# A change to a kernel

A Trainium2 kernel in Tile. Each change is traced through the code before it is run; then its result is given, and at the end why.

## The inputs

From the reference program:

~~~python
D_MODEL = 1024
BATCH = 1
SEQ = 512
DEPTH = 1
EPS = 1e-6
A_HEAD_DIM = 64
A_HEADS_PER_GROUP = 4
A_GROUPS = ((128, 1), (512, 4), (2048, 16))
A_HEADS = A_HEADS_PER_GROUP * len(A_GROUPS)
A_WIDTH = A_HEADS * A_HEAD_DIM
A_OUT = A_HEADS_PER_GROUP * A_HEAD_DIM
A_ROT_DIM = A_HEAD_DIM // 4
A_ROPE_THETA = 500000.0
B_HEADS = 8
B_NOPE = 64
B_ROPE = 32
B_QK = B_NOPE + B_ROPE
B_V = 64
B_Q_RANK = 512
B_KV_RANK = 256
B_ROPE_THETA = 10000.0
B_BLOCK = 128
B_OUT = B_HEADS * B_V
D_FF = 4 * D_MODEL
IN_A = 3 * A_WIDTH
IN_B = B_Q_RANK + B_KV_RANK + B_ROPE
IN_G = 2 * D_MODEL
IN_TOTAL = IN_A + IN_B + IN_G
CHUNK = 64
Q_BLOCK = 128
NEG_BIG = -1e30
EXP_CLIP = 60.0
D_MIX = D_MODEL
N_MIXERS = 4
GROUP_W = D_MIX // N_MIXERS
S5_CH = 16
S5_GROUPS = GROUP_W // S5_CH
S5_STATE = 64
S5_DT_MIN = 1e-3
S5_DT_MAX = 1e-1
HG_HEADS = 4
HG_DH = GROUP_W // HG_HEADS
FOX_HEADS = 4
FOX_DH = GROUP_W // FOX_HEADS
ML_HEADS = 4
ML_DH = GROUP_W // ML_HEADS
ML_CONV = 4
F32 = jnp.float32
def setup_inputs(seed=0):
    out = dict(first_inputs(seed))
    for name, value in second_inputs(seed + 1).items():
        if name != "x":
            out[name + "_2"] = value
    return out
def setup_inputs(seed=0):
    import zlib
    import numpy as np
    out = dict(_drawn_inputs(seed))
    spreads = {}
    factors = {'b_gate': 7.981,
     's5_lambda_re_2': 64.0,
     's5_c_re_2': 2.726,
     'mix_gain_2': 5.301,
     'ln_mix_pre_2': 3.481,
     'ln_mix_post_2': 4.694,
     'ln_ffn_pre_2': 4.369,
     'ln_ffn_post_2': 22.994,
     's5_b_re_2': 2.791,
     's5_b_im_2': 2.947,
     's5_c_im_2': 5.696}
    for name, (base, spread) in spreads.items():
        noise = np.random.default_rng([zlib.crc32(name.encode()), seed]).standard_normal(out[name].shape)
        drawn = base * np.exp(spread * noise) if base else spread * noise
        out[name] = jnp.asarray(drawn.astype(out[name].dtype))
    for name, factor in factors.items():
        out[name] = (out[name] * factor).astype(out[name].dtype)
    return out
~~~

## The kernel

This version passes the check below. Parts that the changes do not touch are left out, as marked.

~~~python
import math
from contextlib import ExitStack, contextmanager
import numpy as np
import concourse.bass as bass
import concourse.tile as tile
from concourse import mybir
from concourse._compat import with_exitstack
F32 = mybir.dt.float32
F32R = mybir.dt.float32r
BF16 = mybir.dt.bfloat16
U32 = mybir.dt.uint32
I32 = mybir.dt.int32
AF = mybir.ActivationFunctionType
OP = mybir.AluOpType
AX = mybir.AxisListType
D = 1024
T = 512
# ... lines 18 to 24 left out
def _units():
    u = {}
    qkv = {"q": 0, "k": 768, "v": 1536}
    def rows(k0, n):
        return [128 * (k0 + i) for i in range(n)]
    for g in range(3):
        for nm in ("q", "k", "v"):
            c = list(range(qkv[nm] + 256 * g, qkv[nm] + 256 * g + 256))
            if nm == "v" and g == 0:
                c += list(range(3072, 3104))
            for h, (k0, n) in enumerate(TMK[len(c)]):
# ... lines 36 to 46 stand in the diff
        u["oa", q] = ("w_o_a", rows(0, 2), list(range(512 * q, 512 * q + 512)))
    for q in range(4):
        u["ob", q] = ("w_o_b", rows(0, 4), list(range(256 * q, 256 * q + 256)))
    for m in range(8):
        u["out", m] = ("w_out", rows(0, 8), list(range(128 * m, 128 * m + 128)))
    for m in range(32):
        u["ff1", m] = ("w_ff1", rows(0, 8), list(range(128 * m, 128 * m + 128)))
    for m in range(8):
        for g, n in enumerate(FF1):
            u["ff2", m, g] = ("w_ff2", rows(sum(FF1[:g]), n), list(range(128 * m, 128 * m + 128)))
    for nm, c0 in (("s5u", 0), ("hq", 256), ("hf", 512), ("fq", 1280), ("fk", 1536), ("mq", 2052), ("mk", 2308)):
        for m in range(2):
            u[nm, m] = ("w_in_2", rows(0, 8), list(range(c0 + 128 * m, c0 + 128 * m + 128)))
    for nm, c0 in (("hi", 768), ("hg", 1024), ("fv", 1792), ("mv", 2564), ("mo", 2820)):
# ... lines 61 to 63 left out
        for h, (k0, n) in enumerate(TMK[len(c)]):
# ... lines 65 to 74 left out
UNITS = _units()
# ... lines 76 to 81 left out
PV = {}
# ... lines 83 to 149 left out
        c0 = c[0]
# ... lines 151 to 178 left out
def program(ctx: ExitStack, tc: tile.TileContext, A, out):
    nc = tc.nc
    PE, ACT, DVE, POOL = nc.tensor, nc.scalar, nc.vector, nc.gpsimd
    GLOBAL = {"xs": 16, "h": 8, "g": 18}
    WB = (3, 5)
    HEAD, TAIL = 3, 3
    cp = ctx.enter_context(tc.tile_pool(name="cst", bufs=1))
    wpool = ctx.enter_context(tc.tile_pool(name="w", bufs=1))
    gpool = ctx.enter_context(tc.tile_pool(name="glob", bufs=1))
    psum = ctx.enter_context(tc.tile_pool(name="ps", bufs=1, space=bass.MemoryType.PSUM))
    dram = ctx.enter_context(tc.tile_pool(name="scr", bufs=1, space=bass.MemoryType.DRAM))
# ... lines 190 to 192 left out
    def phase(name, **bufs):
        with ExitStack() as st:
            CTX.bufs = bufs
            for a, n in (("cp", "c"), ("sp", "s"), ("up", "u")):
                setattr(CTX, a, st.enter_context(tc.tile_pool(name=f"{n}_{name}", bufs=1, reuse_waits="tile")))
            yield
    def u(nm="u", dt=F32, tag="u"):
        if tag in GLOBAL:
            return gpool.tile([128, 512], dt, name=nm, tag=tag, bufs=GLOBAL[tag])
        return CTX.up.tile([128, 512], dt, name=nm, tag=tag, bufs=CTX.bufs[tag])
    def acc():
        return psum.tile([128, 512], F32, name="acc", tag="acc", bufs=4)
    def mps():
        return psum.tile([128, 512], F32, name="mps", tag="mps", bufs=2)
    def ops():
        return psum.tile([128, 512], F32, name="ops", tag="ops", bufs=2)
    def small(n, nm="s", bufs=8, p=128):
        return CTX.sp.tile([p, n], F32, name=nm, tag=f"s{nm}", bufs=bufs)
# ... lines 211 to 217 left out
    ident, ones, tri = (cv(n) for n in ("ident", "ones", "tri"))
    identb = cp.tile([128, 128], BF16, name="identb")
    def pvc(k, i=0, n=1):
        o, _ = PV[k]
        return pv[:, o + i:o + i + n]
# ... lines 223 to 243 left out
    def wunit(*key):
        return wload([key[0] if len(key) == 1 else key])[0]
    def ktiles(units, col=0, n=128):
        return [(hi[:, k, col:col + n], lo[:, k, col:col + n]) for hi, lo in units for k in range(hi.shape[1])]
    def wtile(keys, eng=DVE):
        return ktiles([wload([key], eng=eng)[0] for key in keys])
    def wrows(nm, n, eng=DVE):
        return ktiles([wload([(nm, h)], eng=eng)[0] for h in range(len(TMK[n]))], 0, n)
    def mm3(ps, w, x, first, last):
        PE.matmul(ps, lhsT=w[0], rhs=x[0], start=first, stop=False)
        PE.matmul(ps, lhsT=w[0], rhs=x[1], start=False, stop=False)
        PE.matmul(ps, lhsT=w[1], rhs=x[0], start=False, stop=last)
    def split(src, scale=None, tag="u", nm="sp"):
        hi, lo = u(nm + "h", F32R, tag=tag), u(nm + "l", F32R, tag=tag)
        if scale is None:
            ACT.copy(hi, src)
            DVE.tensor_tensor(lo, src, hi.bitcast(F32), op=OP.subtract)
        else:
            ACT.activation(hi, src, AF.Copy, scale=scale)
            DVE.scalar_tensor_tensor(lo, src, scale, hi.bitcast(F32), op0=OP.mult, op1=OP.subtract)
        return hi, lo
    def last_pe():
        return next(i for i in reversed(nc.cur_bb.bb.instructions) if i.engine == mybir.EngineType.PE)
    ALL = slice(0, T)
    HALF = (slice(0, 256), slice(256, 512))
    def lin(ps, w, xs, ts=ALL, ks=None):
        n = len(xs)
        for k in ks or range(n):
            mm3(ps, w[k], (xs[k][0][:, ts], xs[k][1][:, ts]), k == 0, k == n - 1)
    def lin_fm(xs, keys, eng=DVE):
        ps = acc()
        lin(ps, wtile(keys, eng), xs)
        return ps
    @contextmanager
    def in_order(engine):
        ins = nc.cur_bb.bb.instructions
        mark = ins[-1]
        yield
        start = next(k for k in reversed(range(len(ins))) if ins[k] is mark) + 1
        prev = None
        for i in [i for i in ins[start:] if i.engine == engine]:
            if prev is not None:
                tc.add_manual_dep(i, prev.name, mybir.DependencyInfo(
                    mybir.DependencyClass.NoSync, mybir.DependencyReason.DATA), reason="in order")
            prev = i
# ... lines 289 to 297 left out
    def layer(ms, keys, xs, sink, first=0, carry=None, last=0, post=None, nxt=None, early=0, late=None):
# ... lines 299 to 330 left out
        for i, m in enumerate(body):
# ... lines 332 to 334 left out
            else:
                ps = lin_fm(xs, keys(m), POOL if head and i < 2 else DVE)
            sink(m, ps, ALL)
        if tail:
            ws = {m: wtile(keys(m)) for m in tail}
            for m in tail:
                ps = acc()[:, 0:256]
                lin(ps, ws[m], xs, HALF[0])
                sink(m, ps, HALF[0])
            pss = {m: acc()[:, 0:256] for m in tail}
            woven([mm(pss[m], ws[m], k, HALF[1]) for m in tail for k in range(n)],
                  {3: lambda: post.sums(HALF[0]), 13: lambda: post.spread(HALF[0])})
# ... lines 347 to 352 stand in the diff
            wh, wl = w[k]
            xh, xl = pick(xs[k][0]), pick(xs[k][1])
            mm3(ps, (xh, xl), (wh[:, c0:c0 + n], wl[:, c0:c0 + n]), k == 0, k == K - 1)
    class SumSq:
        def __init__(self):
            self.t, self.seen, self.extra = None, set(), {}
        def add(self, src, ts=ALL, eng=None, keep=False):
            if self.t is None:
                self.t = gpool.tile([128, 512], F32, name="ss", tag="ss", bufs=3)
            n = (ts.start, ts.stop)
            if n == (0, T):
# ... lines 364 to 373 left out
                s = gpool.tile([128, 256], F32, name="sq", tag="sq", bufs=4)
# ... lines 375 to 400 left out
        DVE.tensor_scalar(t.bitcast(I32), xh.bitcast(I32), 1, None, op0=OP.logical_shift_right)
        DVE.tensor_scalar(dst.bitcast(I32), t.bitcast(I32), -1.0, 1597463007.0, op0=OP.mult, op1=OP.add)
        DVE.tensor_scalar(xh, xh, -0.5, None, op0=OP.mult)
        for _ in range(3):
# ... lines 405 to 407 left out
    def spread(r, n=4):
        ps = mps()
        for i in range(n):
            PE.matmul(ps[:, 128 * i:128 * i + 128], lhsT=r[:, i:i + 1].to_broadcast([128, 128]), rhs=ident,
                      start=True, stop=True)
        return ps
    class Post:
        def __init__(self, gk, old, new, pre=None):
            self.gk, self.old, self.new, self.pre, self.ss = gk, old, new, pre, SumSq()
            self.ys = [u("y", tag="h") for _ in range(8)]
        def sink(self, m, ps, ts, part=None):
# ... lines 419 to 424 left out
        def sums(self, ts):
            j0, n = ts.start // 128, (ts.stop - ts.start) // 128
# ... lines 427 to 437 left out
        def spread(self, ts):
            self.R = spread(self.r, 2)[:, 0:256]
# ... lines 440 to 462 left out
    class Pre:
        def __init__(self, gk):
            self.gk, self.ss = gk, SumSq()
            self.xs = [(u("xh", F32R, tag="xs"), u("xl", F32R, tag="xs")) for _ in range(KD)]
            self.r = cp.tile([128, 4], F32, name=f"r_{gk}")
            self.R = None
# ... lines 469 to 471 left out
        def low(self, h, k, ts):
            hi, lo = self.xs[k]
            DVE.scalar_tensor_tensor(lo[:, ts], h[:, ts], pvc(self.gk, k), hi.bitcast(F32)[:, ts],
                                     op0=OP.mult, op1=OP.subtract)
        def rows(self):
            self.R = u("R")
        def sums(self, ts):
            rsq(self.r[:, ts.start // 128:ts.stop // 128], self.ss.sums(ts=ts), D)
        def spread(self, ts):
            ACT.copy(self.R[:, ts], spread(self.r[:, ts.start // 128:ts.stop // 128], 2)[:, 0:256])
    def rope(X, tab, rot, eng):
        m, h = X.shape[0:2]
        half = rot // 2
        t = small(256, "rope", 2)[0:m]
        t1 = t[:, 0:h * rot].rearrange("p (h r) -> p h r", h=h)
        t2 = t[:, h * rot:2 * h * rot].rearrange("p (h r) -> p h r", h=h)
        b = lambda a: a[:, None, :].to_broadcast([m, h, a.shape[1]])
        eng.tensor_tensor(t1, X, b(tab[:, 0:rot]), op=OP.mult)
        eng.tensor_tensor(t2[:, :, 0:half], X[:, :, half:rot], b(tab[:, rot:rot + half]), op=OP.mult)
        eng.tensor_tensor(t2[:, :, half:rot], X[:, :, 0:half], b(tab[:, rot + half:2 * rot]), op=OP.mult)
        eng.tensor_tensor(X, t1, t2, op=OP.add)
    def tokpick(g, j):
        if g == 0:
            return lambda a: a[:, 128 * j:128 * j + 128]
        return lambda a: a[:, j:T:4]
    def mix1(new):
        H = [u("H", tag="h") for _ in range(KD)]
        ropes = CTX.cp.tile([128, nm_ - nr], F32, name="ropes")
        maskb = CTX.cp.tile([128, 768], BF16, name="maskb")
        def rp(k, i, n):
            o = COFF[k][0] - nr + i * n
            return ropes[:, o:o + n]
        xs = []
# ... lines 505 to 519 left out
        zs, ssz = [], [SumSq(), SumSq()]
# ... lines 521 to 530 left out
        def shpick(b):
            lo, hi = max(128 * b - 64, 0), min(128 * b + 64, T)
            return lambda a: a[:, lo:hi]
        picks = [tokpick(g, j) for g in range(2) for j in range(4)] + [shpick(b) for b in range(5)]
        rps = ssx.sums(picks)
        r_tm = CTX.cp.tile([128, 13], F32, name="r_tm")
# ... lines 537 to 539 left out
        RX = u("RX")
        ACT.copy(RX, spread(r_tm))
        zps = mps()
        for c in range(2):
            for j in range(4):
                PE.matmul(zps[:, 4 * c + j:4 * c + j + 1], lhsT=ssz[c].t[:, 128 * j:128 * j + 128],
                          rhs=ones[:, 0:1], start=True, stop=True)
        rho = CTX.cp.tile([128, 8], F32, name="rho")
        r2 = small(4, "r2", 1)
        DVE.tensor_tensor(r2, r_tm[:, 0:4], r_tm[:, 0:4], op=OP.mult)
        for c in range(2):
            q = rho[:, 4 * c:4 * c + 4]
# ... lines 552 to 803 stand in the diff
                ua = wunit("oa", m // 4)
            if m % 2 == 0:
                ub = wunit("ob", m // 2)
            pa, pb = acc(), acc()
            lin(pa, ktiles([ua], 128 * (m % 4)), OA)
            lin(pb, ktiles([ub], 128 * (m % 2)), OB)
            ta, tb = gates[m], gates[8 + m]
            DVE.scalar_tensor_tensor(ta, ta, 1.0, pa, op0=OP.add, op1=OP.mult)
            DVE.scalar_tensor_tensor(tb, tb, 1.0, pb, op0=OP.add, op1=OP.mult)
            POOL.tensor_tensor(ta, ta, tb, op=OP.add)
            mix.append(split(ta, 0.5, tag="g", nm="mx"))
        po = Post("norm_mix_post", A["xT"], new)
# ... lines 816 to 821 stand in the diff
        part = add_part(post)
        for g, n in enumerate(sizes):
            ms = list(range(n0, n0 + n))
            todo = [x for m in ms[lead:] for x in tiles(m)]
            layer(todo, lambda key: [key], xs, sink, first=0 if g else HEAD, carry=carry)
            lead = 1 if g + 1 < len(sizes) else 0
            layer([x for m in range(n0 + n, n0 + n + lead) for x in tiles(m)], lambda key: [key], xs, sink)
# ... lines 829 to 831 left out
            layer(list(range(8)), lambda m: [down(m, g)], [hid[m] for m in ms],
# ... lines 833 to 844 left out
    def ffn1(carry, old, new, between):
# ... lines 846 to 848 left out
        def sink(key, ps, ts):
# ... lines 850 to 852 left out
            hi, lo = (t[:, ts] for t in hid[m])
# ... lines 854 to 862 left out
        po = Post("norm_mlp_post", old, new, r2)
# ... lines 864 to 874 left out
    class S5:
# ... lines 876 to 944 left out
        def maps(self, hb):
# ... lines 946 to 991 left out
            ks = u("ks", tag="s5")
# ... lines 993 to 995 left out
            od, _ = P2OFF["d"]
# ... lines 997 to 1001 left out
            tv = self.TM[hb].rearrange("p (b x) -> p b x", b=4)
# ... lines 1003 to 1005 left out
        def tables(self):
# ... lines 1007 to 1017 left out
            for s_ in range(7):
                n = 1 << s_
                for hb in range(2):
                    src = [f(self.CT[c][hb])[:, :, 0:n] for c in range(2)]
                    dst = [f(self.CT[c][hb])[:, :, n:2 * n] for c in range(2)]
# ... lines 1023 to 1027 left out
    def mix2(carry, old, new, s5):
# ... lines 1029 to 1043 left out
        xs, rt, RX = pre.xs, pre.r, pre.R
# ... lines 1045 to 1051 left out
        DVE.tensor_scalar(rh, rt, 0.5, None, op0=OP.mult)
        with in_order(mybir.EngineType.PE):
            Y, NC = mixers2(xs, rt, rh, RX, first, s5, p2, pc, wglu, causal, hm, one256)
        po, nxt = Post("ln_mix_post_2", old, new), Pre("ln_ffn_pre_2")
# ... lines 1056 to 1058 left out
    def mixers2(xs, rt, rh, RX, first, s5, p2, pc, wglu, causal, hm, one256):
        def fm(nm, m, sink, eng=DVE):
            w, ps = wtile([(nm, m)], eng), acc()
            lin(ps, w, xs, ks=range(0, 4))
            yield
            lin(ps, w, xs, ks=range(4, 8))
            sink(m, ps)
            yield
        def tm(nm, sink, n=256, eng=DVE):
            us = wrows(nm, n, eng)
            for j in range(4):
                ps = acc()
# ... lines 1071 to 1083 stand in the diff
            return [i for i in ins[k + 1:] if i.engine == engine and i.opcode == "Activation"]
        def last(engine):
            return next(i for i in reversed(nc.cur_bb.bb.instructions) if i.engine == engine)
        def two(nm, tag="u"):
            ts = [u(nm, tag=tag), u(nm, tag=tag)]
            return ts, [ts[j // 2][:, 256 * (j % 2):256 * (j % 2) + 256] for j in range(4)]
        f4 = lambda a: a.rearrange("p (b c) -> p b c", b=4)
        hsl = lambda h: slice(64 * h, 64 * h + 64)
        ACTE = mybir.EngineType.Activation
        mark = last(ACTE)
# ... lines 1094 to 1100 left out
        def s5_in(hb):
# ... lines 1102 to 1108 left out
            C, S = s5.CT[0][hb], s5.CT[1][hb]
# ... lines 1110 to 1122 left out
            X = [u("s5x") for _ in range(2)]
# ... lines 1124 to 1208 left out
                end = CTX.sp.tile([128, 4], F32, name="end", tag="end", bufs=3)[:, 0:n]
# ... lines 1210 to 1215 left out
        G = CTX.cp.tile([128, 4, 12], F32, name="G")
        _, HV = two("hv", "g")
# ... lines 1218 to 1417 left out
        class Headnorm:
            def __init__(self, O, mul, extra, gi, nm):
                self.O, self.mul, self.extra, self.gi = O, mul, extra, gi
                self.res = [(u(nm + "h", F32R), u(nm + "l", F32R)) for _ in range(2)]
            def part(self, i):
                O = self.O[i]
# ... lines 1424 to 1548 left out
        cm = gates_2b()
# ... lines 1550 to 1552 left out
        po = [ops(), ops()]
# ... lines 1554 to 1576 left out
        HO, _ = two("ho", "h")
# ... lines 1578 to 1588 left out
        MO, _ = two("mo")
# ... lines 1590 to 1615 left out
        items = [(i, h) for i in range(4) for h in range(4)]
        P, PT, cpo, cfl = {}, {}, {}, {}
# ... lines 1618 to 1635 left out
    def ffn2(carry, old, new):
        pre = carry[1]
        pre.rows()
        R = pre.R
# ... lines 1640 to 1656 left out
        po = Post("ln_ffn_post_2", old, new, pre.r)
        groups(FF2, lambda m: [("gate", m), ("up", m)], pre.xs, sink, carry, lambda m, g: ("down", m, g), hid, po, None)
# ... lines 1659 to 1684 left out
~~~

## The check

Each version is built for the chip and then run in the instruction-level simulator with its race detector on. The run must end, and the outputs must be finite and agree with the reference within bounds. A version can fail by a data race, a semaphore race, a deadlock, NaN or inf, wrong values, a read of memory that it has not written, or a refusal by the build. The simulator fills memory that was never written with NaN and refuses most reads of bytes that still belong to an earlier tile. Tile gives a tile its slot at its first write; tiles of one tag take their slots in the order in which the code first writes them, while other ready work may be reordered; a deadlock over slots is found when the kernel is built.

## Change 1, to the kernel above

~~~diff
--- before.py
+++ after.py
@@ -36,11 +36,12 @@
                 u[f"A{nm}{g}", h] = ("w_in", rows(k0, n), c)
     for m in range(6):
         u["Bz", m] = ("w_in", rows(0, 8), list(range(2304 + 128 * m, 2432 + 128 * m)))
-    for hh in range(2):
-        for h in range(2):
-            u["uq", hh, h] = ("mla_w_uq", rows(2 * h, 2), list(range(384 * hh, 384 * hh + 384)))
-    for hh in range(2):
-        u["ukv", hh] = ("mla_w_ukv", rows(0, 2), list(range(512 * hh, 512 * hh + 512)))
+    heads = lambda hs, w, c0, n: [w * h + c0 + i for h in hs for i in range(n)]
+    u["uqr"] = ("mla_w_uq", rows(0, 4), heads(range(8), 96, 64, 32))
+    u["uv"] = ("mla_w_ukv", rows(0, 2), heads(range(8), 128, 64, 64))
+    for p in range(4):
+        u["uq", p] = ("mla_w_uq", rows(0, 4), heads((2 * p, 2 * p + 1), 96, 0, 64))
+        u["uk", p] = ("mla_w_ukv", rows(0, 2), heads((2 * p, 2 * p + 1), 128, 0, 64))
     for m in range(16):
         u["G", m] = ("w_in", rows(0, 8), list(range(3104 + 128 * m, 3232 + 128 * m)))
     for q in range(2):
@@ -347,6 +348,20 @@
             for m in tail:
                 sink(m, pss[m], HALF[1])
             post.apply(HALF[0], nxt)
+    class Fill:
+        def __init__(self):
+            self.plan, self.later = [], None
+        def __call__(self, n=1):
+            for _ in range(n):
+                f, self.later = self.later, None
+                while self.plan:
+                    self.later = next(self.plan[0], 0)
+                    if self.later != 0:
+                        break
+                    self.later = None
+                    self.plan.pop(0)
+                if f is not None:
+                    f()
     def lin_tm(ps, xs, pick, w, c0, n):
         K = len(xs)
         for k in range(K):
@@ -552,252 +567,8 @@
             DVE.tensor_tensor(q, zps[:, 4 * c:4 * c + 4], r2, op=OP.mult)
             rsq(q, q, (512, 256)[c])
             DVE.tensor_tensor(q, q, r_tm[:, 0:4], op=OP.mult)
-        OG = {}
-        scr = dram.tile([3, T, 8], F32, name="scr")
-        kpeT = u("kpeT")[0:32]
-        def proj_v(g):
-            us = wrows(f"Av{g}", 288 if g == 0 else 256)
-            nt = 5 if g == 0 else 4
-            n = 288 if g == 0 else 256
-            V = []
-            for j in range(nt):
-                ps = acc()
-                m = 64 if g == 0 and j in (0, 4) else 128
-                lin_tm(ps[0:m, 0:n], xs, shpick(j) if g == 0 else tokpick(g, j), us, 0, n)
-                if j % 2 == 0:
-                    vt = u("va", tag="g")
-                v = vt[:, 256 * (j % 2):256 * (j % 2) + 256]
-                rc = 8 + j if g == 0 else 4 + j
-                ACT.activation(v[0:m], ps[0:m, 0:256], AF.Copy, scale=r_tm[0:m, rc:rc + 1])
-                if g == 0:
-                    kp = small(32, "kp", 2)
-                    ACT.activation(kp[0:m], ps[0:m, 256:288], AF.Copy, scale=r_tm[0:m, rc:rc + 1])
-                    rope(kp[0:m, None, :], rp("ropeS", j, 64)[0:m], 32, POOL)
-                    tp = mps()
-                    PE.transpose(tp[0:32, 0:m], kp[0:m], ident[0:m, 0:m])
-                    t0 = max(128 * j - 64, 0)
-                    ACT.copy(kpeT[:, t0:t0 + m], tp[0:32, 0:m])
-                V.append(v)
-            return V
-        def proj_qk(g, nm):
-            us = wrows(f"A{nm}{g}", 256)
-            res = [u(f"{nm}T", tag="g"), u(f"{nm}T", tag="g")]
-            for jp in range(2):
-                tp = mps()
-                tpv = tp.rearrange("p (a j t) -> p a j t", a=2, j=2)
-                for jj in range(2):
-                    j = 2 * jp + jj
-                    ps = acc()
-                    lin_tm(ps[:, 0:256], xs, tokpick(g, j), us, 0, 256)
-                    if jj == 0:
-                        tt = u("tm")
-                    t = tt[:, 256 * jj:256 * jj + 256]
-                    ACT.activation(t, ps[:, 0:256], AF.Copy, scale=r_tm[:, 4 * (g > 0) + j:4 * (g > 0) + j + 1])
-                    rope(t.rearrange("p (h d) -> p h d", h=4)[:, :, 0:16], rp("ropeA", 4 * (g > 0) + j, 32), 16, POOL)
-                    for a in range(2):
-                        PE.transpose(tpv[:, a, jj, :], t[:, 128 * a:128 * a + 128], ident)
-                for a in range(2):
-                    dst = res[a][:, 256 * jp:256 * jp + 256]
-                    (ACT.copy if a == 0 else DVE.tensor_copy)(dst, tpv[:, a].rearrange("p j t -> p (j t)"))
-            return res
-        def attn_a(g, QT, KT, V):
-            st = small(32, "st", 3)
-            stv = st.rearrange("p (j e) -> p j e", j=4)
-            OG[g] = [u("og", tag="h"), u("og", tag="h")]
-            def blocks(j):
-                if g:
-                    return [(128 * j, 128, V[j])]
-                lo, hi = max(128 * j - 64, 0), min(128 * j + 192, T)
-                mid = 128 * j + 64
-                return [(lo, mid - lo, V[j]), (mid, hi - mid, V[j + 1])]
-            step = 1 if g == 0 else 2
-            for j0 in range(0, 4, step):
-                js = range(j0, j0 + step)
-                nb = len(blocks(j0))
-                W = sum(x[1] for x in blocks(j0))
-                mo = 256 * min(j0, 1) if g == 0 else 512 + 128 * (g - 1)
-                po = ops()
-                pov = po[:, 0:256 * step].rearrange("p (a j t) -> p a j t", a=2, j=step)
-                for e in range(2):
-                    rr = slice(64 * e, 64 * e + 64)
-                    S = acc()
-                    P = u("P")
-                    tp = mps()
-                    PT = u("PT")
-                    Sv, Pv = (x.rearrange("p (j a k) -> p j a k", j=step, a=2)[:, :, :, 0:W] for x in (S, P))
-                    tpv, PTv = (x.rearrange("p (j a b q) -> p j a b q", j=step, a=2, b=nb) for x in (tp, PT))
-                    for jj, j in enumerate(js):
-                        k0 = blocks(j)[0][0]
-                        for a in range(2):
-                            PE.matmul(Sv[:, jj, a], lhsT=QT[a][rr, 128 * j:128 * j + 128],
-                                      rhs=KT[a][rr, k0:k0 + W], start=True, stop=False)
-                            PE.matmul(Sv[:, jj, a], lhsT=identb, rhs=maskb[:, mo:mo + W], start=False, stop=True)
-                    nm = stv[:, j0:j0 + step, e:4:2]
-                    DVE.tensor_reduce(nm, Sv, axis=AX.X, op=OP.max)
-                    DVE.tensor_scalar(nm, nm, -0.125, None, op0=OP.mult)
-                    for jj, j in enumerate(js):
-                        for a in range(2):
-                            h = 2 * a + e
-                            ACT.activation(Pv[:, jj, a], Sv[:, jj, a], AF.Exp, scale=0.125,
-                                           bias=stv[:, j, h:h + 1], accum_out=stv[:, j, 4 + h:5 + h])
-                    for jj, j in enumerate(js):
-                        for a in range(2):
-                            for b, (c0, w, _) in enumerate(blocks(j)):
-                                o = c0 - blocks(j)[0][0]
-                                PE.transpose(tpv[0:w, jj, a, b], Pv[:, jj, a, o:o + w], ident)
-                    cpy = DVE.tensor_copy if e == 0 else ACT.copy
-                    if W == 128 * nb:
-                        cpy(PT, tp)
-                    else:
-                        for b, (c0, w, _) in enumerate(blocks(j0)):
-                            cpy(PTv[0:w, 0, :, b], tpv[0:w, 0, :, b])
-                    for jj, j in enumerate(js):
-                        for a in range(2):
-                            h = 2 * a + e
-                            for b, (c0, w, vt) in enumerate(blocks(j)):
-                                PE.matmul(pov[rr, a, jj], lhsT=vt[0:w, 64 * h:64 * h + 64],
-                                          rhs=PTv[0:w, jj, a, b], start=(b == 0), stop=(b == nb - 1))
-                for a in range(2):
-                    dst = OG[g][a]
-                    if g == 0:
-                        dst = dst[:, None, 128 * j0:128 * j0 + 128]
-                    else:
-                        dst = dst.rearrange("p (t j) -> p j t", j=4)[:, j0:j0 + step, :]
-                    (ACT.copy if a == 0 else DVE.tensor_copy)(dst, pov[:, a])
-            pat = "(j p) e -> p j e" if g == 0 else "(p j) e -> p j e"
-            nc.sync.dma_start(out=scr[g].rearrange(pat, j=4), in_=stv)
-        def combine_a():
-            sn = small(96, "sn", 1)
-            snv = sn.rearrange("p (g i e) -> p g i e", g=3, i=4)
-            for g in range(3):
-                nc.sync.dma_start(out=snv[:, g], in_=scr[g].rearrange("(i p) e -> p i e", p=128))
-            M = small(16, "cm", 1)
-            Mv = M.rearrange("p (i h) -> p i h", i=4)
-            w = small(48, "cw", 1)
-            wv = w.rearrange("p (g i h) -> p g i h", g=3, i=4)
-            w2 = small(48, "cw2", 1)
-            w2v = w2.rearrange("p (g i h) -> p g i h", g=3, i=4)
-            DVE.tensor_tensor(Mv, snv[:, 0, :, 0:4], snv[:, 1, :, 0:4], op=OP.min)
-            DVE.tensor_tensor(Mv, Mv, snv[:, 2, :, 0:4], op=OP.min)
-            for g in range(3):
-                DVE.tensor_tensor(wv[:, g], Mv, snv[:, g, :, 0:4], op=OP.subtract)
-            ACT.activation(w, w, AF.Exp)
-            for g in range(3):
-                DVE.tensor_tensor(w2v[:, g], wv[:, g], snv[:, g, :, 4:8], op=OP.mult)
-            DVE.tensor_tensor(Mv, w2v[:, 0], w2v[:, 1], op=OP.add)
-            DVE.tensor_tensor(Mv, Mv, w2v[:, 2], op=OP.add)
-            DVE.reciprocal(M, M)
-            for g in range(3):
-                DVE.tensor_tensor(wv[:, g], wv[:, g], Mv, op=OP.mult)
-            for a in range(2):
-                for g in range(3):
-                    ps = mps()
-                    for i in range(4):
-                        for e in range(2):
-                            h = 2 * a + e
-                            PE.matmul(ps[64 * e:64 * e + 64, 128 * i:128 * i + 128],
-                                      lhsT=wv[:, g, i, h:h + 1].to_broadcast([128, 64]),
-                                      rhs=ident, start=True, stop=True)
-                    DVE.tensor_tensor(OG[g][a], ps, OG[g][a], op=OP.mult)
-                    if g:
-                        POOL.tensor_tensor(OG[0][a], OG[0][a], OG[g][a], op=OP.add)
-        sB = 96 ** -0.5
-        def proj_b(hh):
-            uq = ktiles([wunit("uq", hh, h) for h in range(2)], 0, 384)
-            qT = [u("qT", tag="g") for _ in range(4)]
-            kT = [u("kT", tag="g") for _ in range(4)]
-            Vb = []
-            for j in range(4):
-                ps = acc()
-                lin_tm(ps[:, 0:384], zs[0:4], tokpick(0, j), uq, 0, 384)
-                t = u("tmb")[:, 0:384]
-                ACT.activation(t, ps[:, 0:384], AF.Copy, scale=rho[:, j:j + 1])
-                tv = t.rearrange("p (h d) -> p h d", h=4)
-                rope(tv[:, :, 64:96], rp("ropeB", j, 64), 32, DVE)
-                tp = mps()
-                for h in range(4):
-                    PE.transpose(tp[0:96, 128 * h:128 * h + 128], tv[:, h, :], ident)
-                for h in range(4):
-                    (ACT.copy if h % 2 else DVE.tensor_copy)(qT[h][0:96, 128 * j:128 * j + 128],
-                                                             tp[0:96, 128 * h:128 * h + 128])
-            ukv = ktiles([wunit("ukv", hh)], 0, 512)
-            for h in range(4):
-                POOL.tensor_copy(kT[h][64:96, :], kpeT)
-            for j in range(4):
-                ps = acc()
-                lin_tm(ps, zs[4:6], tokpick(0, j), ukv, 0, 512)
-                if j % 2 == 0:
-                    t2, v2 = u("tmk"), u("vb", tag="g")
-                t = t2[:, 256 * (j % 2):256 * (j % 2) + 256].rearrange("p (h d) -> p h d", h=4)
-                v = v2[:, 256 * (j % 2):256 * (j % 2) + 256].rearrange("p (h d) -> p h d", h=4)
-                pv_ = ps.rearrange("p (h d) -> p h d", h=4)
-                ACT.activation(t, pv_[:, :, 0:64], AF.Copy, scale=rho[:, 4 + j:5 + j])
-                DVE.tensor_scalar(v, pv_[:, :, 64:128], rho[:, 4 + j:5 + j], None, op0=OP.mult)
-                Vb.append(v)
-                tp = mps()
-                for h in range(4):
-                    PE.transpose(tp[0:64, 128 * h:128 * h + 128], t[:, h, :], ident)
-                for h in range(4):
-                    (ACT.copy if h % 2 else DVE.tensor_copy)(kT[h][0:64, 128 * j:128 * j + 128],
-                                                             tp[0:64, 128 * h:128 * h + 128])
-            return qT, kT, Vb
-        OB = []
-        def attn_b(qT, kT, Vb):
-            for a in range(2):
-                rl = small(8, "rl", 2)
-                po = ops()
-                for i in range(4):
-                    for e in range(2):
-                        h = 2 * a + e
-                        S = acc()
-                        PE.matmul(S, lhsT=qT[h][0:96, 128 * i:128 * i + 128], rhs=kT[h][0:96, :],
-                                  start=True, stop=True)
-                        mx = small(1, "mxb", 6)
-                        DVE.tensor_reduce(mx, S, axis=AX.X, op=OP.max)
-                        DVE.tensor_scalar(mx, mx, -sB, None, op0=OP.mult)
-                        P = u("P")
-                        ACT.activation(P, S, AF.Exp, scale=sB, bias=mx, accum_out=rl[:, 2 * i + e:2 * i + e + 1])
-                        tp = mps()
-                        for kt in range(4):
-                            PE.transpose(tp[:, 128 * kt:128 * kt + 128], P[:, 128 * kt:128 * kt + 128], ident)
-                        PT = u("PT")
-                        (ACT.copy if e else DVE.tensor_copy)(PT, tp)
-                        for kt in range(4):
-                            PE.matmul(po[64 * e:64 * e + 64, 128 * i:128 * i + 128], lhsT=Vb[kt][:, h, :],
-                                      rhs=PT[:, 128 * kt:128 * kt + 128], start=(kt == 0), stop=(kt == 3))
-                DVE.reciprocal(rl, rl)
-                lb = mps()
-                for i in range(4):
-                    for e in range(2):
-                        PE.matmul(lb[64 * e:64 * e + 64, 128 * i:128 * i + 128],
-                                  lhsT=rl[:, 2 * i + e:2 * i + e + 1].to_broadcast([128, 64]),
-                                  rhs=ident, start=True, stop=True)
-                ob = u("ob", tag="h")
-                ACT.copy(ob, lb)
-                DVE.tensor_tensor(ob, po, ob, op=OP.mult)
-                OB.append(ob)
-        for g in range(3):
-            V = proj_v(g)
-            Q = proj_qk(g, "q")
-            K = proj_qk(g, "k")
-            attn_a(g, Q, K, V)
-        mark = last_pe()
-        combine_a()
-        attn_b(*proj_b(0))
-        attn_b(*proj_b(1))
-        mark2 = last_pe()
-        hb = CTX.cp.tile([128, 16], F32, name="hb")
-        DVE.tensor_scalar(hb, pvc("b_gate", 0, 16), 0.5, None, op0=OP.mult)
-        gates = []
-        for m in range(16):
-            with tc.issue_after(mark if m < 8 else mark2):
-                ps = lin_fm(xs, [("G", m)])
-            gt = u("gt", tag="g")
-            DVE.tensor_tensor(gt, ps, RX, op=OP.mult)
-            ACT.activation(gt, gt, AF.Tanh, scale=0.5, bias=hb[:, m:m + 1])
-            gates.append(gt)
-        OA = [split(OG[0][a], nm="oa", tag="z") for a in range(2)]
-        OB = [split(o, nm="ob", tag="z") for o in OB]
+        with in_order(mybir.EngineType.PE):
+            gates, OA, OB = mixers1(xs, zs, r_tm, rho, RX, rp, maskb, shpick)
         mix = []
         for m in range(8):
             if m % 4 == 0:
@@ -816,6 +587,320 @@
         pre = Pre("norm_mlp_pre")
         layer(list(range(8)), lambda m: [("out", m)], mix, po.sink, last=TAIL, post=po, nxt=pre)
         return po, pre
+    def mixers1(xs, zs, r_tm, rho, RX, rp, maskb, shpick):
+        fill = Fill()
+        scr = dram.tile([3, T, 8], F32, name="scr")
+        kpeT = u("kpeT")[0:32]
+        QKV = {g: {} for g in range(3)}
+        def proj_v(g):
+            n = 288 if g == 0 else 256
+            us = wrows(f"Av{g}", n)
+            V = QKV[g]["v"] = []
+            for j in range(5 if g == 0 else 4):
+                ps = acc()
+                m = 64 if g == 0 and j in (0, 4) else 128
+                lin_tm(ps[0:m, 0:n], xs, shpick(j) if g == 0 else tokpick(g, j), us, 0, n)
+                if j % 2 == 0:
+                    vt = u("va", tag="g")
+                v = vt[:, 256 * (j % 2):256 * (j % 2) + 256]
+                rc = 8 + j if g == 0 else 4 + j
+                ACT.activation(v[0:m], ps[0:m, 0:256], AF.Copy, scale=r_tm[0:m, rc:rc + 1])
+                V.append(v)
+                turn = None
+                if g == 0:
+                    kp = small(32, "kp", 3)
+                    ACT.activation(kp[0:m], ps[0:m, 256:288], AF.Copy, scale=r_tm[0:m, rc:rc + 1])
+                    rope(kp[0:m, None, :], rp("ropeS", j, 64)[0:m], 32, POOL)
+                    def turn(kp=kp, m=m, t0=max(128 * j - 64, 0)):
+                        tp = mps()
+                        PE.transpose(tp[0:32, 0:m], kp[0:m], ident[0:m, 0:m])
+                        ACT.copy(kpeT[:, t0:t0 + m], tp[0:32, 0:m])
+                yield turn
+        def proj_qk(g, nm):
+            us = wrows(f"A{nm}{g}", 256)
+            res = QKV[g][nm] = [u(f"{nm}T", tag="g"), u(f"{nm}T", tag="g")]
+            tps = {}
+            for j in range(4):
+                ps = acc()
+                lin_tm(ps[:, 0:256], xs, tokpick(g, j), us, 0, 256)
+                if j % 2 == 0:
+                    tt = u("tm")
+                t = tt[:, 256 * (j % 2):256 * (j % 2) + 256]
+                ACT.activation(t, ps[:, 0:256], AF.Copy, scale=r_tm[:, 4 * (g > 0) + j:4 * (g > 0) + j + 1])
+                rope(t.rearrange("p (h d) -> p h d", h=4)[:, :, 0:16], rp("ropeA", 4 * (g > 0) + j, 32), 16, POOL)
+                def turn(j=j, t=t):
+                    if j % 2 == 0:
+                        tps[j] = mps().rearrange("p (a j t) -> p a j t", a=2, j=2)
+                    tpv = tps[j - j % 2]
+                    for a in range(2):
+                        PE.transpose(tpv[:, a, j % 2, :], t[:, 128 * a:128 * a + 128], ident)
+                    if j % 2:
+                        for a in range(2):
+                            dst = res[a][:, 128 * (j - 1):128 * (j + 1)]
+                            (ACT.copy if a == 0 else DVE.tensor_copy)(dst, tpv[:, a].rearrange("p j t -> p (j t)"))
+                yield turn
+        VB = [u("vb", tag="g") for _ in range(4)]
+        QR = [u("qr", tag="g") for _ in range(2)]
+        kT = [u("kT", tag="g") for _ in range(4)]
+        qT = {}
+        sB = 96 ** -0.5
+        rq = CTX.cp.tile([128, 4], F32, name="rq")
+        RK = u("RK")
+        def rows_b():
+            DVE.tensor_scalar(rq, rho[:, 0:4], sB, None, op0=OP.mult)
+            ACT.copy(RK, spread(rho[:, 4:8]))
+        def proj_qr():
+            us = ktiles([wunit("uqr")], 0, 256)
+            for j in range(4):
+                ps = acc()
+                lin_tm(ps[:, 0:256], zs[0:4], tokpick(0, j), us, 0, 256)
+                if j % 2 == 0:
+                    tt = u("tm")
+                t = tt[:, 256 * (j % 2):256 * (j % 2) + 256]
+                ACT.copy(t, ps[:, 0:256])
+                tv = t.rearrange("p (h d) -> p h d", h=8)
+                for hs in (slice(0, 4), slice(4, 8)):
+                    rope(tv[:, hs], rp("ropeB", j, 64), 32, POOL)
+                def turn(j=j, t=t):
+                    tp = mps()
+                    for a in range(2):
+                        PE.transpose(tp[:, 128 * a:128 * a + 128], t[:, 128 * a:128 * a + 128], ident)
+                    for a in range(2):
+                        (DVE.tensor_copy if a else ACT.copy)(QR[a][:, 128 * j:128 * j + 128],
+                                                             tp[:, 128 * a:128 * a + 128])
+                yield turn
+            for k in kT:
+                POOL.tensor_copy(k[64:96], kpeT)
+        def proj_vb():
+            us = ktiles([wunit("uv")], 0, 512)
+            for j in range(4):
+                ps = acc()
+                lin_tm(ps, zs[4:6], tokpick(0, j), us, 0, 512)
+                ACT.activation(VB[j], ps, AF.Copy, scale=rho[:, 4 + j:5 + j])
+                yield
+        def proj_pair(p):
+            w = wtile([("uq", p)])
+            ps = acc()
+            lin(ps, w, zs[0:4])
+            for e in range(2):
+                h = 2 * p + e
+                qT[h] = u("qT", tag="g")
+                ACT.copy(qT[h][0:64], ps[64 * e:64 * e + 64])
+                POOL.tensor_copy(qT[h][64:96], QR[h // 4][32 * (h % 4):32 * (h % 4) + 32])
+            yield
+            w = wtile([("uk", p)])
+            ps = acc()
+            lin(ps, w, zs[4:6])
+            for e in range(2):
+                rr = slice(64 * e, 64 * e + 64)
+                DVE.tensor_tensor(kT[2 * (p % 2) + e][0:64], ps[rr], RK[rr], op=OP.mult)
+            yield
+        OG = {(g, jp): u("og", tag="h") for g in range(3) for jp in range(2)}
+        st = [small(32, "st", 3) for _ in range(3)]
+        stv = [t.rearrange("p (j e) -> p j e", j=4) for t in st]
+        pos = {}
+        class ItemA:
+            def __init__(self, g, j0, e):
+                self.g, self.j0, self.e = g, j0, e
+                self.step = 2 if g else 1
+                self.js = range(j0, j0 + self.step)
+                self.nb = len(self.blocks(j0))
+                self.W = sum(x[1] for x in self.blocks(j0))
+            def blocks(self, j):
+                if self.g:
+                    return [(128 * j, 128, j)]
+                lo, hi = max(128 * j - 64, 0), min(128 * j + 192, T)
+                mid = 128 * j + 64
+                return [(lo, mid - lo, j), (mid, hi - mid, j + 1)]
+            def view(self, x, nb):
+                return x.rearrange("p (j a b q) -> p j a b q", j=self.step, a=2, b=nb)
+            def scores(self):
+                g, j0, e, W, step = self.g, self.j0, self.e, self.W, self.step
+                rr = slice(64 * e, 64 * e + 64)
+                mo = 256 * min(j0, 1) if g == 0 else 512 + 128 * (g - 1)
+                S, self.P = acc(), u("P")
+                Sv, Pv = (self.view(x, 1)[:, :, :, 0, 0:W] for x in (S, self.P))
+                for jj, j in enumerate(self.js):
+                    k0 = self.blocks(j)[0][0]
+                    for a in range(2):
+                        PE.matmul(Sv[:, jj, a], lhsT=QKV[g]["q"][a][rr, 128 * j:128 * j + 128],
+                                  rhs=QKV[g]["k"][a][rr, k0:k0 + W], start=True, stop=False)
+                        PE.matmul(Sv[:, jj, a], lhsT=identb, rhs=maskb[:, mo:mo + W], start=False, stop=True)
+                s = stv[g]
+                nm = s[:, j0:j0 + step, e:4:2]
+                DVE.tensor_reduce(nm, Sv, axis=AX.X, op=OP.max)
+                DVE.tensor_scalar(nm, nm, -0.125, None, op0=OP.mult)
+                for jj, j in enumerate(self.js):
+                    for a in range(2):
+                        h = 2 * a + e
+                        ACT.activation(Pv[:, jj, a], Sv[:, jj, a], AF.Exp, scale=0.125,
+                                       bias=s[:, j, h:h + 1], accum_out=s[:, j, 4 + h:5 + h])
+                if e and self.js[-1] == 3:
+                    pat = "(j p) e -> p j e" if g == 0 else "(p j) e -> p j e"
+                    nc.sync.dma_start(out=scr[g].rearrange(pat, j=4), in_=s)
+            def turn(self):
+                tp, self.PT = mps(), u("PT")
+                Pv = self.view(self.P, 1)
+                tpv, PTv = (self.view(x, self.nb) for x in (tp, self.PT))
+                for jj, j in enumerate(self.js):
+                    for a in range(2):
+                        for b, (c0, w, _) in enumerate(self.blocks(j)):
+                            o = c0 - self.blocks(j)[0][0]
+                            PE.transpose(tpv[0:w, jj, a, b], Pv[:, jj, a, 0, o:o + w], ident)
+                cpy = DVE.tensor_copy if self.e == 0 else ACT.copy
+                if self.W == 128 * self.nb:
+                    cpy(self.PT, tp)
+                else:
+                    for b, (c0, w, _) in enumerate(self.blocks(self.j0)):
+                        cpy(PTv[0:w, 0, :, b], tpv[0:w, 0, :, b])
+            def out(self):
+                g, jp, e = self.g, self.j0 // 2, self.e
+                if (g, jp) not in pos:
+                    pos[g, jp] = ops()
+                po = pos[g, jp].rearrange("p (j h d) -> p j h d", j=2, h=4)
+                PTv = self.view(self.PT, self.nb)
+                for jj, j in enumerate(self.js):
+                    for a in range(2):
+                        h = 2 * a + e
+                        for b, (c0, w, v) in enumerate(self.blocks(j)):
+                            PE.matmul(po[:, j % 2, h], lhsT=PTv[0:w, jj, a, b],
+                                      rhs=QKV[g]["v"][v][0:w, 64 * h:64 * h + 64], start=(b == 0),
+                                      stop=(b == self.nb - 1))
+                if e and self.js[-1] % 2:
+                    (ACT.copy if jp else DVE.tensor_copy)(OG[g, jp], pos[g, jp])
+        def weights_a():
+            half_unit = lambda nm: gpool.tile([128, 256], F32, name=nm, tag="sq", bufs=4)
+            sn, cw = half_unit("sn")[:, 0:192], half_unit("cw")
+            s5_ = sn.rearrange("p (o i g e) -> p o i g e", o=2, i=4, g=3)
+            for o, pat in enumerate(("(i p) e -> p i e", "(p i) e -> p i e")):
+                for g in range(3):
+                    nc.sync.dma_start(out=s5_[:, o, :, g], in_=scr[g].rearrange(pat, i=4))
+            sv = sn.rearrange("p (x g e) -> p x g e", x=8, g=3)
+            M = cw[:, 0:32].rearrange("p (x h) -> p x h", x=8)
+            w, w2 = (cw[:, c:c + 96].rearrange("p (x g h) -> p x g h", x=8, g=3) for c in (32, 128))
+            DVE.tensor_tensor(M, sv[:, :, 0, 0:4], sv[:, :, 1, 0:4], op=OP.min)
+            DVE.tensor_tensor(M, M, sv[:, :, 2, 0:4], op=OP.min)
+            for g in range(3):
+                DVE.tensor_tensor(w[:, :, g], M, sv[:, :, g, 0:4], op=OP.subtract)
+            ACT.activation(w, w, AF.Exp)
+            DVE.tensor_tensor(w2, w, sv[:, :, :, 4:8], op=OP.mult)
+            DVE.tensor_tensor(M, w2[:, :, 0], w2[:, :, 1], op=OP.add)
+            DVE.tensor_tensor(M, M, w2[:, :, 2], op=OP.add)
+            DVE.reciprocal(M, M)
+            for g in range(3):
+                DVE.tensor_tensor(w[:, :, g], w[:, :, g], M, op=OP.mult)
+            for (g, jp), o in OG.items():
+                x = 4 * (g > 0) + 2 * jp
+                ov = o.rearrange("p (j h d) -> p j h d", j=2, h=4)
+                DVE.tensor_tensor(ov, ov, w[:, x:x + 2, g, :, None].to_broadcast([128, 2, 4, 64]), op=OP.mult)
+        OA = []
+        def combine_a():
+            for a in range(2):
+                ps = acc()
+                for g in range(3):
+                    for j in range(4):
+                        dst = ps[:, 128 * j:128 * j + 128] if g == 0 else ps[:, j:T:4]
+                        PE.matmul(dst, lhsT=OG[g, j // 2][:, 256 * (j % 2) + 128 * a:256 * (j % 2) + 128 * a + 128],
+                                  rhs=ident, start=(g == 0 and j == 0), stop=(g == 2 and j == 3))
+                OA.append(split(ps, nm="oa", tag="g"))
+        OB, rls = [], {}
+        class ItemB:
+            def __init__(self, p, i, e):
+                self.p, self.i, self.e = p, i, e
+            def scores(self):
+                p, i, e = self.p, self.i, self.e
+                if i == 0 and e == 0:
+                    rls[p] = small(8, "rl", 2)
+                S = acc()
+                PE.matmul(S, lhsT=qT[2 * p + e][0:96, 128 * i:128 * i + 128], rhs=kT[2 * (p % 2) + e][0:96],
+                          start=True, stop=True)
+                mx = small(1, "mxb", 6)
+                DVE.tensor_reduce(mx, S, axis=AX.X, op=OP.max)
+                DVE.tensor_scalar(mx, mx, rq[:, i:i + 1], -1.0, op0=OP.mult, op1=OP.mult)
+                self.P = u("P")
+                ACT.activation(self.P, S, AF.Exp, scale=rq[:, i:i + 1], bias=mx,
+                               accum_out=rls[p][:, 2 * i + e:2 * i + e + 1])
+            def turn(self):
+                tp, self.PT = mps(), u("PT")
+                for kt in range(4):
+                    PE.transpose(tp[:, 128 * kt:128 * kt + 128], self.P[:, 128 * kt:128 * kt + 128], ident)
+                (ACT.copy if self.e else DVE.tensor_copy)(self.PT, tp)
+            def out(self):
+                p, i, e = self.p, self.i, self.e
+                if i == 0 and e == 0:
+                    pos["b", p] = ops()
+                po, h = pos["b", p], 2 * p + e
+                for kt in range(4):
+                    PE.matmul(po[:, 128 * i + 64 * e:128 * i + 64 * e + 64],
+                              lhsT=self.PT[:, 128 * kt:128 * kt + 128], rhs=VB[kt][:, 64 * h:64 * h + 64],
+                              start=(kt == 0), stop=(kt == 3))
+                if i == 3 and e == 1:
+                    rl, o = rls[p], u("ob")
+                    DVE.reciprocal(rl, rl)
+                    v = lambda x: x.rearrange("p (x d) -> p x d", d=64)
+                    DVE.tensor_tensor(v(o), v(po), rl[:, :, None].to_broadcast([128, 8, 64]), op=OP.mult)
+                    ends.append(lambda: self.end(o))
+            def end(self, o):
+                tp = mps()
+                for i in range(4):
+                    PE.transpose(tp[:, 128 * i:128 * i + 128], o[:, 128 * i:128 * i + 128], ident)
+                OB.append(split(tp, nm="ob", tag="h"))
+        hb = CTX.cp.tile([128, 16], F32, name="hb")
+        DVE.tensor_scalar(hb, pvc("b_gate", 0, 16), 0.5, None, op0=OP.mult)
+        gates = {}
+        def gate(m, tag):
+            w, ps = wtile([("G", m)]), acc()
+            lin(ps, w, xs, ks=range(0, 4))
+            yield
+            lin(ps, w, xs, ks=range(4, 8))
+            gt = gates[m] = u("gt", tag=tag)
+            DVE.tensor_tensor(gt, ps, RX, op=OP.mult)
+            ACT.activation(gt, gt, AF.Tanh, scale=0.5, bias=hb[:, m:m + 1])
+            yield
+        order = [0, 8, 1, 9, 2, 10, 3, 11, 4, 12, 5, 13, 6, 14, 7, 15]
+        for g in range(3):
+            fill.plan.extend([proj_v(g), proj_qk(g, "q"), proj_qk(g, "k")])
+        fill.plan.extend([proj_qr(), proj_vb(), proj_pair(0)] + [gate(m, "g") for m in order[0:2]])
+        fill(14)
+        rows_b()
+        items = [ItemA(0, j, e) for j in range(4) for e in range(2)]
+        items += [ItemA(g, j, e) for g in (1, 2) for j in (0, 2) for e in range(2)]
+        items += [ItemB(p, i, e) for p in range(4) for i in range(4) for e in range(2)]
+        fills = [2, 1, 2, 1, 2, 1, 2, 1] + [3] * 4 + [4, 4, 3, 3]
+        fills += [0] * 32
+        ends = []
+        turned = outed = 0
+        for n in range(len(items) + 4):
+            if n < len(items):
+                if n >= 16 and (n - 16) % 8 == 0:
+                    p = (n - 16) // 8
+                    if p < 3:
+                        fill.plan.append(proj_pair(p + 1))
+                    else:
+                        fill.plan.extend(gate(m, "z") for m in order[2:14])
+                items[n].scores()
+                fill(fills[n] if n < 16 else 1 if n % 8 in (1, 3) or n >= 40 and n % 2 else 0)
+            if n == 24:
+                combine_a()
+            lag = 1 if n < 16 else 2
+            while turned < len(items) and turned <= n - lag:
+                items[turned].turn()
+                turned += 1
+            todo, ends[:] = ends[:], []
+            for f in todo:
+                f()
+            while outed < turned and outed <= n - lag - 1:
+                items[outed].out()
+                outed += 1
+                if outed == 16:
+                    weights_a()
+        fill(2)
+        for f in ends:
+            f()
+        fill.plan.extend(gate(m, "g") for m in order[14:16])
+        while fill.plan:
+            fill()
+        return gates, OA, OB
     def groups(sizes, tiles, xs, sink, carry, down, hid, post, nxt, between=()):
         n0 = 0
         lead = 0
@@ -1071,13 +1156,8 @@
                 lin_tm(ps[:, 0:n], xs, tokpick(0, j), us, 0, n)
                 sink(j, ps)
                 yield
-        plan = []
-        def fill(n=1):
-            for _ in range(n):
-                while plan:
-                    if next(plan[0], 0) is None:
-                        break
-                    plan.pop(0)
+        fill = Fill()
+        plan = fill.plan
         def traced(engine, since):
             ins = nc.cur_bb.bb.instructions
             k = next(k for k in reversed(range(len(ins))) if ins[k] is since)
~~~

### Trace

1. Hunks in order.
 - `_units`: `uq`/`ukv` become `uqr`, `uv`, `uq,p`, `uk,p`, with strided column lists.
 - `Fill`: a work plan with one deferred callable.
 - `mix1`: inline code moves into `mixers1` under `in_order(PE)`. It touches tags u, g (18 slots), h (8), z, sq (4), and acc (4), mps (2), ops (2).
 - `mixers2`: local `fill` becomes `Fill()`, with `plan = fill.plan`.

2. Units. `uqr` is 4 row tiles x 256 columns = 1024 and `uv` is 2 x 512 = 1024, the size of an 8 x 128 unit. `96h+64..96h+95` are the rotary q columns and `128h+64..` are v, matching the old slices `64:96` and `64:128`. The packing around `c0 = c[0]` is left out and cannot be judged; `Av0` already had a broken column run.

3. Does `Fill` lose or misplace a turn? `f, self.later = self.later, None`, then the plan advances, then `f()`. An exhausted generator gives 0, is popped, and the loop continues. A yielded None breaks, so `mixers2` steps as before. Each turn runs one call after its own step.

4. Step numbers: v0 1-5, q0 6-9, k0 10-13, v1 14-17, q1 18-21, k1 22-25, v2 26-29, q2 30-33, k2 34-37, qr 38-41, vb 42-45, pair 0 46-47, gates 48-51. `fill(14)` includes the last k0 turn, so item 0 has its operands. The fills for n=0..7 sum to 12, reaching 26, so item 8 has k1. Those for n=8..11 reach 38, so item 12 has k2. Those for n=12..15 reach 52, so item 16 has pair 0. The kT rotary rows are copied at step 42, after every kpeT turn.

5. Is kT overwritten early? Pair 1 runs at n=17 and 19. Pair 2 writes `kT[0..1]` at n=27, after the pair 0 scores of n=16..23. Pair 3 writes `kT[2..3]` at n=35, after n=24..31. Every reader precedes the new write in the code, so Tile orders them.

6. Tag g, 18 slots, with PE fixed in order. Can a slot wait depend on a PE instruction behind it?
 - n=11: the g0 tiles are gone, leaving g1 and g2 with 12.
 - n=13, before step 46: one g1 `va`, six of g2, QR 2, kT 4, VB 4 = 17. `qT[0]` makes 18 and `qT[1]` must wait for item 11's output matmuls, later in the same n.
 - The waiter is an ACT copy, not PE. Next on PE are item 12's transposes and item 11's output, which need P12 and PT11, not qT. The copy holds one acc bank only. No cycle.

7. n=14 has 18 live, and gate 0's `gt` waits for scores 15, the last readers of q2 and k2. The banks around it are S14, uk, gate 0, S15: four, with uq's released after item 11's output. S15 runs and frees four slots.

8. n=24: VB 4, kT 4, `QR[1]`, two qT, two gates = 13; OA adds 4 for 17. `qT[4]` fits at n=25. `qT[5]` waits for scores 31 while its acc is held, leaving three banks rotating for S26..S31 and uk. Pair 3 repeats this shape against scores 39. It clears as well.

9. The `mix` loop afterwards: OA 4, gates 7 and 15, mix 0..5 (12) = 18. Mix 6 waits for `lin(pa)` of m=7, OA's last reader. That matmul needs only acc banks freed by m=5's DVE multiplies and does not depend on mix 6, and this loop is outside `in_order`.

10. Tag h: six OG tiles, freed by `combine_a` at n=24; the first OB split comes at n=27, and four pairs give 8. The eight `y` tiles are first written in `layer`, after OB's readers. Tag z: the old code kept 12 split tiles there and the new one keeps 12 gates. The first such write falls near n=43, after zs's last reader at n=35.

11. The u bound is left out. P(n) ahead of PT(n-2) in tag order could bind, but P(n-2) is freed by transposes into mps, which need neither tile. Persistent RX and RK plus the pipelined tiles show no cycle.

12. mps: `tps[j]` is held from turn j=0 to j=1 and item turns use the other bank, each emptied by a copy. Never three held at once.

13. PSUM bits. `combine_a` has `start=(g == 0 and j == 0)`: that clears the bank over all four quadrants, g0's j=1..3 find clear bits and overwrite, then `ps[:, j:T:4]` adds where every column is set. This follows the Trainium skill's PSUM page: one `first_mm` on the first matmul, disjoint columns for the others, PE in order. In `out`, each group closes before the next start in its bank, so a clear harms nothing.

14. ItemA shapes. g0 view: 1x2x2x128 = 512, W=192 for j=0 and 3, with partial copies of `[0:w]` only and matmuls reading `PTv[0:w]`; nothing unwritten is read. g1 view: 2x2x1x128, W=128, full copy. V block j covers `max(128j-64,0)`, agreeing with `blocks`.

15. Weights. `s5_` is 2x4x3x8 = 192, filled by six DMAs. o=0 is token 128i+p and o=1 is 4p+i, and `x = 4 * (g > 0) + 2 * jp` selects the matching layout. M, w and w2 occupy 0:32, 32:128, 128:224 of 256. The third scr store is issued in scores 15 and the read comes at n=18; Tile tracks the DRAM tile, as in the old path.

16. Scaling in B. q is unscaled, and the score is multiplied by `rq = rho*sB` in both the maximum and the Exp. k nope is scaled by RK, kpe already by r_tm, v by `rho[4+j]`. Equivalent to the old algebra.

17. Engine legality. POOL copies `QR[96:128]` to `[64:96]`, SBUF only. DVE reads `ps[rr]` from PSUM and `RK[rr]` from SBUF, one PSUM input. ACT copies `ps[64:128]` to `[0:64]`. Widths are 32 or 64 at 32-aligned starts.

18. The last item's output comes at n=50 and its end at n=51, inside `range(52)`. OB has four entries in pair order; all 16 gates are drained by `while fill.plan`.

19. Weighing: no fault followed through. The riskiest point is g at 18 slots under the PE chain, where `qT[1]` and gate 0 wait; it closes because item 11's `out` and item 15's `scores` need neither. What remains is the unseen u bound and unit packing. The forecast is a pass.

Verdict before the run: it passes the check (chance of passing: 80 in 100).

### Result

The version passed the check.

## Why change 1 passed

A near version produced NaN or inf:

~~~text
NonfiniteError: scr_556 has 4096 nan elements, 100%
~~~

From that version to this one:

~~~diff
--- before.py
+++ after.py
@@ -736,4 +736,7 @@
                         ACT.activation(Pv[:, jj, a], Sv[:, jj, a], AF.Exp, scale=0.125,
                                        bias=s[:, j, h:h + 1], accum_out=s[:, j, 4 + h:5 + h])
+                if e and self.js[-1] == 3:
+                    pat = "(j p) e -> p j e" if g == 0 else "(p j) e -> p j e"
+                    nc.sync.dma_start(out=scr[g].rearrange(pat, j=4), in_=s)
             def turn(self):
                 tp, self.PT = mps(), u("PT")
@@ -766,7 +769,4 @@
                 if e and self.js[-1] % 2:
                     (ACT.copy if jp else DVE.tensor_copy)(OG[g, jp], pos[g, jp])
-                    if jp:
-                        pat = "(j p) e -> p j e" if g == 0 else "(p j) e -> p j e"
-                        nc.sync.dma_start(out=scr[g].rearrange(pat, j=4), in_=stv[g])
         def weights_a():
             half_unit = lambda nm: gpool.tile([128, 256], F32, name=nm, tag="sq", bufs=4)
@@ -879,6 +879,4 @@
                     else:
                         fill.plan.extend(gate(m, "z") for m in order[2:14])
-                if n == 16:
-                    weights_a()
                 items[n].scores()
                 fill(fills[n] if n < 16 else 1 if n % 8 in (1, 3) or n >= 40 and n % 2 else 0)
@@ -895,4 +893,6 @@
                 items[outed].out()
                 outed += 1
+                if outed == 16:
+                    weights_a()
         fill(2)
         for f in ends:
~~~

`weights_a` could most easily have broken this. It reads all three `scr[g]` and scales all six `OG` tiles, while the outputs run behind the scores. In the near version it was called at `if n == 16:`, before `items[n].scores()`. By then only items 0 to 13 had run `out`. The store of `scr[2]` stood in `out` of item 15 (g=2, j0=2, e=1), reached at n=18. The code therefore read `scr[2]` before its first write. One slice is 512 x 8 = 4096 elements, which matches "4096 nan elements, 100%". `OG[2, 1]` was also scaled before its first write, and the late copy would then have overwritten it unscaled. The message does not reach that second fault.

Here the store sits in `scores` under `if e and self.js[-1] == 3:`, so `scr[2]` is stored at n=15. `if outed == 16:` calls `weights_a` straight after item 15's `out` at n=18, where `OG[2, 1]` is copied. `combine_a` follows at n=24. The deciding rule comes from the code and the message: Tile orders a read behind writes already issued in the code and cannot order it behind a later one.

On a chip. No chip run of this version is shown, and a pass in the simulator leaves that open.

The trace in hindsight. The forecast was right. Step 15 decided it for `scr`: stored in scores 15, read at n=18. No step checked that `OG[2, 1]` is written before `weights_a` scales it; `if outed == 16:` closes that.

Step 8 is false twice. "`qT[5]` waits for scores 31": with 18 slots taken, `qT[2]` is last read by item 30 (i=3, e=0), so scores 30 frees a slot. "Pair 3 repeats this shape against scores 39": `qT[4]` is last read by item 38.

Step 11 guessed at the left-out u bound, and step 2 left the packing open. The pass shows that neither stopped this build and run.

To carry over. When a change staggers scores, turns and outputs, find the loop trip at which each input of a combining step (here the stored statistics and the output tiles) is first written, and check that the combining call is issued after the last of them.
